# A change to a kernel

A Trainium2 kernel in raw Bass. Each change is traced through the code before it is run; then its result is given, and at the end why.

## The inputs

From the reference program:

~~~python
D_MODEL = 1024
BATCH = 1
SEQ = 512
DEPTH = 2
GRID_W = 64
CTX_LEN = 256
N_Q_HEADS = 8
N_KV_HEADS = 2
Q_PER_KV = N_Q_HEADS // N_KV_HEADS
HEAD_DIM = 64
WINDOW = 128
ATTN_BLOCK = WINDOW
ROPE_THETA = 10000.0
FNET_GROUPS = 4
FNET_GROUP_DIM = 128
ATTN_WIDTH = N_Q_HEADS * HEAD_DIM
KV_WIDTH = N_KV_HEADS * HEAD_DIM
FNET_WIDTH = FNET_GROUPS * FNET_GROUP_DIM
AB_IN_WIDTH = ATTN_WIDTH + 2 * KV_WIDTH + FNET_WIDTH
AB_OUT_WIDTH = ATTN_WIDTH + FNET_WIDTH
SGU_GROUPS = 8
SGU_GROUP_DIM = 128
SGU_WIDTH = SGU_GROUPS * SGU_GROUP_DIM
SGU_CHUNK = 128
PEER_HEADS = 8
PEER_NKEYS = 128
PEER_TOPK = 16
PEER_KEY_DIM = 256
PEER_EXPERTS = PEER_NKEYS * PEER_NKEYS
PEER_BLOCK = 128
N_MOD = 6
N_EVEN = (DEPTH + 1) // 2
N_ODD = DEPTH // 2
RMS_EPS = 1e-6
NEG_INF = -1e30
kernel_name = "hybrid_dit_swa_fnet_sgu_peer"
_drawn_inputs = setup_inputs
def setup_inputs(seed: int = 0) -> dict:
    key = jax.random.key(seed)
    ks = jax.random.split(key, 21)
    D = D_MODEL
    def nrm(k, shape, s):
        return jax.random.normal(k, shape, jnp.float32) * s
    return {
        "x": nrm(ks[0], (BATCH, SEQ, D), 1.0),
        "c": nrm(ks[1], (BATCH, D), 1.0),
        "ctx": nrm(ks[2], (BATCH, CTX_LEN, D), 1.0),
        "c_ctx": nrm(ks[3], (D,), 1.0),
        "ada_w": nrm(ks[4], (DEPTH, D, N_MOD * D), 0.3 * D ** -0.5),
        "ada_b": nrm(ks[5], (DEPTH, N_MOD * D), 0.02),
        "norm_mix_w": 1.0 + nrm(ks[6], (DEPTH, D), 0.02),
        "norm_ffn_w": 1.0 + nrm(ks[7], (DEPTH, D), 0.02),
        "ab_w_in": nrm(ks[8], (N_EVEN, D, AB_IN_WIDTH), D ** -0.5),
        "ab_w_out": nrm(ks[9], (N_EVEN, AB_OUT_WIDTH, D), AB_OUT_WIDTH ** -0.5),
        "attn_sink": nrm(ks[10], (N_EVEN, N_Q_HEADS), 0.5),
        "gs_w_in": nrm(ks[11], (N_ODD, D, 2 * SGU_WIDTH), D ** -0.5),
        "gs_norm_w": 1.0 + nrm(ks[12], (N_ODD, SGU_WIDTH), 0.02),
        "gs_w_s": nrm(ks[13], (N_ODD, SGU_GROUPS, SGU_CHUNK, SGU_CHUNK), SGU_CHUNK ** -0.5),
        "gs_b_s": 1.0 + nrm(ks[14], (N_ODD, SGU_GROUPS, SGU_CHUNK), 0.1),
        "gs_w_out": nrm(ks[15], (N_ODD, SGU_WIDTH, D), SGU_WIDTH ** -0.5),
        "peer_w_q": nrm(ks[16], (DEPTH, D, PEER_HEADS * PEER_KEY_DIM), D ** -0.5),
        "peer_keys": nrm(ks[17], (DEPTH, PEER_HEADS, 2, PEER_NKEYS, PEER_KEY_DIM // 2), (PEER_KEY_DIM // 2) ** -0.5),
        "peer_u": nrm(ks[18], (DEPTH, PEER_EXPERTS, D), D ** -0.5),
        "peer_v": nrm(ks[19], (DEPTH, PEER_EXPERTS, D), 1.0),
        "norm_out_w": 1.0 + nrm(ks[20], (D,), 0.02),
    }
def setup_inputs(seed=0):
    import zlib
    import numpy as np
    out = dict(_drawn_inputs(seed))
    spreads = {}
    factors = {'ctx': 3.51,
     'c_ctx': 2.764,
     'norm_mix_w': 5.601,
     'attn_sink': 8.0,
     'gs_norm_w': 8.0,
     'gs_b_s': 3.606,
     'norm_out_w': 2.95}
    for name, (base, spread) in spreads.items():
        noise = np.random.default_rng([zlib.crc32(name.encode()), seed]).standard_normal(out[name].shape)
        drawn = base * np.exp(spread * noise) if base else spread * noise
        out[name] = __import__('jax').numpy.asarray(drawn.astype(out[name].dtype))
    for name, factor in factors.items():
        out[name] = (out[name] * factor).astype(out[name].dtype)
    return out
~~~

## The kernel

This version passes the check below. Parts that the changes do not touch are left out, as marked.

~~~python
from contextlib import ExitStack
import numpy as np
import concourse.bass as bass
from concourse import mybir
F32 = mybir.dt.float32
F32R = mybir.dt.float32r
BF16 = mybir.dt.bfloat16
U32 = mybir.dt.uint32
ALU = mybir.AluOpType
ACT = mybir.ActivationFunctionType
AX = mybir.AxisListType
P = 128
D = 1024
KD = D // P
SEQ = 512
NB = SEQ // P
CTX = 256
NCB = CTX // P
DEPTH = 2
N_MOD = 6
HEADS, KV_HEADS, HEAD_DIM = 8, 2, 64
Q_PER_KV = HEADS // KV_HEADS
SCALE = HEAD_DIM ** -0.5
# ... lines 24 to 27 left out
PH, NKEYS, TOPK = 8, 128, 16
HS = 2 * PH
HK = PH * TOPK
TG = 8
FETCHED = 2
# ... lines 33 to 39 left out
SH_M, SC_M, G_M, SH_F, SC_F, G_F = range(N_MOD)
ROW_C, ROW_CCTX, ROW_MIX, ROW_FFN, ROW_OUT, ROW_SGU = 0, 8, 16, 32, 48, 56
SMALL_ROWS = 64
ADA_ROWS = N_MOD * KD
class Lay:
    def __init__(self, nc, tag, at, size):
        self.nc, self.tag, self.at, self.end = nc, tag, at, at + size
    def sb(self, name, shape, dt=F32):
        size = mybir.dt.size(dt)
        for n in shape[1:]:
            size *= n
        got = self.nc.alloc_sbuf_tensor_at(f"{self.tag}_{name}", shape, dt, offset=self.at)
        self.at += -(-size // 32) * 32
        assert self.at <= self.end, (name, self.at, self.end)
        return got
class Room:
# ... lines 56 to 66 left out
    def sb(self, name, shape, dt=F32):
        return self.stack.enter_context(self.nc.sbuf_tensor(f"{self.tag}_{name}", shape, dt))
    def ps(self, name, shape, dt=F32):
        return self.stack.enter_context(self.nc.psum_tensor(f"{self.tag}_{name}", shape, dt))
    def sem(self, name):
        self.sems.append(self.nc.alloc_semaphore(f"{self.tag}_{name}"))
        return self.sems[-1]
# ... lines 74 to 82 left out
def three_passes(nc, out, w_hi, w_lo, x_hi, x_lo, first, last):
    nc.tensor.matmul(out, w_hi, x_hi, start=first, stop=False)
    nc.tensor.matmul(out, w_hi, x_lo, start=False, stop=False)
    return nc.tensor.matmul(out, w_lo, x_hi, start=False, stop=last)
class Modulations:
# ... lines 88 to 92 left out
        self.nc, self.tiles, self.ada = nc, t["ada_tiles"], ada
        self.cond = room.sb("cond", [P, KD, self.COL])
        self.pick = room.sb("pick", [P, 2])
        self.bias = room.sb("bias", [P, DEPTH * ADA_ROWS])
# ... lines 97 to 99 left out
        self.s_in = [room.sem(f"vector_in{j}") for j in range(2)]
        self.s_mm, self.s_flat, self.s_taken = (room.sem(n) for n in ("vector_mm", "vector_flat", "vector_taken"))
# ... lines 102 to 138 left out
    def take_vector(self, dve, v):
        dve.wait_ge(self.s_mm, self.STEPS * v + 3)
        at = slice(v * KD, (v + 1) * KD)
# ... lines 142 to 145 left out
def front_phase(nc, t, xT, small, ident, ones, eps, iota, hi, lo, ring, mods, kvcT, mixT, mod,
                split_at, mix_at):
    TILES, ROPED, KV = 6 + FG, 5, 4
    with Room(nc, "front") as r:
# ... lines 150 to 160 left out
        S = 4
        scaled = [r.sb(f"scaled{j}", [P, SEQ]) for j in range(S)]
        modded = [r.sb(f"modded{j}", [P, SEQ]) for j in range(S)]
        w_hi = [r.sb(f"w_hi{j}", [P, KD, P], F32R) for j in range(2)]
        w_lo = [r.sb(f"w_lo{j}", [P, KD, P], F32R) for j in range(2)]
# ... lines 166 to 175 left out
        s_square, s_pair, s_sum, s_std, s_rstd, s_gain, s_low = (
            r.sem(x) for x in ("square", "pair", "sum", "std", "rstd", "gain", "low"))
# ... lines 178 to 180 left out
        s_hi, s_lo, s_mm, s_out, s_kv, s_kept = (
            r.sem(x) for x in ("w_hi", "w_lo", "multiplied", "taken", "kv", "kv_taken"))
# ... lines 183 to 214 left out
        def _(pe):
# ... lines 216 to 221 left out
            def total(square, ps, n, first):
# ... lines 223 to 267 left out
        def _(act):
# ... lines 269 to 272 left out
            def flatten(v):
                if v >= 1:
                    act.wait_ge(mods.s_mm, mods.STEPS * v)
                for h in range(2):
                    act.wait_ge(mods.s_mm, mods.STEPS * v + h + 1)
                    act.activation(mods.flat[:, h * 512:(h + 1) * 512], bank[2 * v + h][:, :],
                                   ACT.Copy).then_inc(mods.s_flat, 1)
            def split_hi(m):
                act.wait_ge(s_w[m % 2], 16 * (m // 2 + 1))
                if m >= 2:
                    act.wait_ge(s_mm, m - 1)
                act.activation(w_hi[m % 2][:, :, :], ring[m % 2][:, :, :], ACT.Copy).then_inc(s_hi, 1)
            def take(m):
                act.wait_ge(s_kv if KV <= m < KV + 2 else s_mm, m - KV + 1 if KV <= m < KV + 2 else m + 1)
                act.activation(mixT[:, m, :], out[m % 2][:, :], ACT.Copy).then_inc(s_out, 1)
            def context(k):
                act.wait_ge(s_c_scaled, k + 1)
                act.activation(c_hi[:, k, :], scaled[k % S][:, 0:CTX], ACT.Identity,
                               bias=mod(0, SH_M, 1)[:, k:k + 1]).then_inc(s_c_moved, 1)
# ... lines 292 to 294 left out
            act.wait_ge(s_sum, 1)
            act.activation(x_rstd[:, :], out[0][:, :], ACT.Sqrt, bias=eps[:, 0:1], scale=1.0 / D).then_inc(s_std, 1)
# ... lines 297 to 300 left out
            act.wait_ge(s_sum, 2)
            act.activation(c_rstd[:, :], out[1][:, 0:CTX], ACT.Sqrt, bias=eps[:, 0:1], scale=1.0 / D).then_inc(s_std, 1)
            flatten(1)
            split_hi(0)
            for k in range(KD):
# ... lines 306 to 309 left out
                act.activation(hi[:, k, :], scaled[k % S][:, :], ACT.Identity,
                               bias=mod(0, SH_M)[:, k:k + 1]).then_inc(s_x_moved, 1)
            split_hi(1)
            for m in range(TILES):
# ... lines 314 to 319 left out
                if KV <= m < KV + 2:
                    act.wait_ge(s_mm, m + 1)
                    act.activation(kvcT[:, m - KV, :], kv[m - KV], ACT.Copy).then_inc(s_kept, 1)
        @block.vector
        def _(dve):
            nc.vector.memset(mods.cond[:, :, :], 0.0).then_inc(s_clear, 1)
            nc.vector.memset(ones[:, :], 1.0).then_inc(s_set, 1)
            nc.vector.memset(eps[:, :], EPS).then_inc(s_set, 1)
            dve.wait_ge(s_turn, 1)
            nc.vector.tensor_copy(small[:, :], turned[:, 0:SMALL_ROWS]).then_inc(s_col, 1)
            nc.vector.tensor_copy(mods.bias[:, :], turned[:, P:P + 96]).then_inc(s_col, 1)
# ... lines 331 to 333 left out
            def pairs(square, first):
                for i in range(KD // 2):
                    dve.wait_ge(s_square, first + 2 * i + 2)
                    nc.vector.tensor_tensor(square[:, 2 * i, :], square[:, 2 * i, :], square[:, 2 * i + 1, :],
                                            ALU.add).then_inc(s_pair, 1)
            def split_lo(m):
                dve.wait_ge(s_hi, m + 1)
                nc.vector.tensor_tensor(w_lo[m % 2][:, :, :], ring[m % 2][:, :, :], f32(w_hi[m % 2][:, :, :]),
                                        ALU.subtract).then_inc(s_lo, 1)
# ... lines 343 to 351 left out
            nc.vector.tensor_scalar(x_gain[:, :], mod(0, SC_M), 1.0, None, ALU.add).then_inc(s_gain, 1)
            nc.vector.tensor_scalar(c_gain[:, :], mod(0, SC_M, 1), 1.0, None, ALU.add).then_inc(s_gain, 1)
            weight = small[:, ROW_MIX:ROW_MIX + KD]
            dve.wait_ge(s_gain, 2)
            nc.vector.tensor_tensor(x_gain[:, :], x_gain[:, :], weight, ALU.mult).then_inc(s_gain, 1)
            nc.vector.tensor_tensor(c_gain[:, :], c_gain[:, :], weight, ALU.mult).then_inc(s_gain, 1)
            dve.wait_ge(s_rstd, 2)
            dve.wait_ge(s_gain, 4)
            for k in range(KD):
                if k >= S:
                    dve.wait_ge(s_x_moved, k - S + 1)
                nc.vector.scalar_tensor_tensor(out=scaled[k % S][:, :], in0=xT[:, k, :], scalar=x_gain[:, k:k + 1],
                                               in1=x_rstd[:, :], op0=ALU.mult, op1=ALU.mult).then_inc(s_x_scaled, 1)
                if k == 1:
                    split_lo(0)
            def context(k):
# ... lines 368 to 371 left out
                nc.vector.scalar_tensor_tensor(out=scaled[k % S][:, 0:CTX], in0=ctxT[:, k, :],
                                               scalar=c_gain[:, k:k + 1], in1=c_rstd[:, :], op0=ALU.mult,
                                               op1=ALU.mult).then_inc(s_c_scaled, 1)
            def context_low(k):
                dve.wait_ge(s_c_moved, k + 1)
                nc.vector.scalar_tensor_tensor(out=c_lo[:, k, :], in0=scaled[k % S][:, 0:CTX],
                                               scalar=mod(0, SH_M, 1)[:, k:k + 1], in1=f32(c_hi[:, k, :]),
                                               op0=ALU.add, op1=ALU.subtract).then_inc(s_c_low, 1)
            def rope(m):
# ... lines 381 to 383 left out
                nc.vector.tensor_tensor(spun[m % 2][:, :], bank[m % 2][:, :], sin[:, :], ALU.mult).then_inc(s_sin, 1)
                nc.vector.tensor_tensor(mixT[:, m, :], mixT[:, m, :], cos[:, :], ALU.mult).then_inc(s_cos, 1)
                dve.wait_ge(s_sin, m + 1)
                dve.wait_ge(s_cos, m + 1)
                nc.vector.tensor_tensor(mixT[:, m, :], mixT[:, m, :], spun[m % 2][:, :], ALU.add).then_inc(s_add, 1)
            split_lo(1)
            context(0)
            context(1)
            for m in range(2, TILES):
# ... lines 393 to 398 left out
                split_lo(m)
# ... lines 400 to 402 left out
def final_phase(nc, src, weight, ones, eps, plain, out):
    with Room(nc, "nout") as r:
        square = r.sb("square", [P, KD, SEQ])
        rstd = r.sb("rstd", [P, SEQ])
        total = r.ps("total", [P, 512])
        s_sq, s_pair, s_sum, s_std, s_rstd, s_n = (r.sem(x) for x in ("sq", "pair", "sum", "std", "rstd", "normed"))
        s_out = r.sem("written")
        block = r.block()
        @block.sync
        def _(sp):
            for k in range(0, KD, 2):
                sp.wait_ge(s_n, k + 2)
                sp.dma_start(out[:, k:k + 2, :], plain[:, k:k + 2, :]).then_inc(s_out, 16)
            sp.wait_ge(s_out, 16 * KD // 2)
        @block.tensor
        def _(pe):
            for i in range(KD // 2):
                pe.wait_ge(s_pair, i + 1)
                mm = nc.tensor.matmul(total[:, :], ones[:, :], square[:, 2 * i, :],
                                      start=(i == 0), stop=(i == KD // 2 - 1))
            mm.then_inc(s_sum, 1)
        @block.scalar
        def _(act):
            for k in range(KD):
                act.activation(square[:, k, :], src[:, k, :], ACT.Square).then_inc(s_sq, 1)
            act.wait_ge(s_sum, 1)
            act.activation(rstd[:, :], total[:, :], ACT.Sqrt, bias=eps[:, 0:1], scale=1.0 / D).then_inc(s_std, 1)
        @block.vector
        def _(dve):
            for i in range(KD // 2):
                dve.wait_ge(s_sq, 2 * i + 2)
                nc.vector.tensor_tensor(square[:, 2 * i, :], square[:, 2 * i, :], square[:, 2 * i + 1, :],
                                        ALU.add).then_inc(s_pair, 1)
            dve.wait_ge(s_std, 1)
            nc.vector.reciprocal(rstd[:, :], rstd[:, :]).then_inc(s_rstd, 1)
            dve.wait_ge(s_rstd, 1)
# ... lines 439 to 445 stand in the diff
        gain = r.sb("gain", [P, KD])
        S = 4
        scaled = [r.sb(f"scaled{j}", [P, SEQ]) for j in range(S)]
# ... lines 449 to 468 stand in the diff
        def _(pool):
            for k in range(KD):
                pool.wait_ge(s_moved, k + 1)
                nc.gpsimd.tensor_tensor(lo[:, k, :], modded[k % S][:, :], f32(hi[:, k, :]),
# ... lines 473 to 500 stand in the diff
                act.wait_ge(s_in[j], q * 16 + 16)
                act.wait_ge(s_mm, q * 2 + j + 1)
# ... lines 503 to 515 stand in the diff
                    act.wait_ge(s_low, k - S + 1)
# ... lines 517 to 523 stand in the diff
            for j in range(2):
                take(tiles // 2 - 1, j)
# ... lines 526 to 553 stand in the diff
    with Room(nc, "attn") as r:
        mask = r.sb("mask", [P, 2, P])
        sink = r.sb("sink", [P, HEADS])
        v = r.sb("v", [P, NB + NCB, P])
        s_sb = [r.sb(f"scores{j}", [P, KEYS]) for j in range(2)]
        prob = [r.sb(f"prob{j}", [P, KEYS]) for j in range(2)]
        pT = [r.sb(f"probT{j}", [P, KEYS // P, Q_PER_KV, P]) for j in range(2)]
        stat = r.sb("stat", [P, 2, 8])
        ps_s = [r.ps(f"ps_s{j}", [P, 2, 512]) for j in range(2)]
        ps_t = r.ps("ps_t", [P, 2, 512])
        ps_o = r.ps("ps_o", [P, 512])
        names = ("in", "vt", "v", "s", "sc", "ctx", "mx", "nm", "exp", "den", "rec", "norm", "tr", "pt", "pv",
                 "ohi", "olo", "dft")
        q = {x: r.sem(x) for x in names}
        block = r.block()
        units = [(n, g, j) for n in range(NB) for j in range(Q_PER_KV) for g in range(KV_HEADS)]
# ... lines 570 to 574 left out
        def _(sp):
# ... lines 576 to 581 left out
            for v in range(mods.FIRST + 2, mods.COUNT):
                sp.wait_ge(mods.s_mm, mods.STEPS * (v - 2) + 2)
# ... lines 584 to 586 left out
        def _(pe):
            for b in range(NB + NCB):
                src = vT[:, b * P:(b + 1) * P] if b < NB else vcT[:, (b - NB) * P:(b - NB + 1) * P]
                mm = nc.tensor.transpose(ps_t[:, b // 4, (b % 4) * P:(b % 4 + 1) * P], src, ident[:, :])
# ... lines 591 to 604 left out
            def turn(u):
# ... lines 606 to 612 left out
                for b in range(blocks):
                    mm = nc.tensor.transpose(ps_t[:, b // 4, (b % 4) * P:(b % 4 + 1) * P],
                                             prob[u % 2][:, b * P:(b + 1) * P], ident[:, :])
# ... lines 616 to 653 left out
        def _(act):
# ... lines 655 to 660 left out
            def exponentials(u):
# ... lines 662 to 668 left out
                act.activation(prob[u % 2][:, 0:c + CTX], s_sb[u % 2][:, 0:c + CTX], ACT.Exp, bias=st[:, 1:2],
                               scale=SCALE, accum_out=st[:, 2:3]).then_inc(q["exp"], 1)
                act.activation(st[:, 3:4], sink[:, h:h + 1], ACT.Exp, bias=st[:, 1:2]).then_inc(q["exp"], 1)
# ... lines 672 to 685 left out
        def _(dve):
# ... lines 687 to 691 left out
            def low_half(n):
                dve.wait_ge(q["ohi"], n + 1)
                nc.vector.tensor_tensor(lo[:, 0:Q_PER_KV, n * P:(n + 1) * P],
                                        ps_o[:, :].rearrange("p (j n) -> p j n", n=P),
                                        f32(hi[:, 0:Q_PER_KV, n * P:(n + 1) * P]), ALU.subtract).then_inc(q["olo"], 1)
            def front(u):
# ... lines 698 to 704 left out
                for i, (b, side) in enumerate(spans(n)):
# ... lines 706 to 708 left out
                    else:
                        last = nc.vector.tensor_tensor(s_sb[u % 2][:, part], ps_s[u % 2][:, 0, part], mask[:, side, :],
# ... lines 711 to 714 left out
                dve.sem_inc(q["sc"], 1)
# ... lines 716 to 744 left out
def fourier_phase(nc, t, fT, tables, hi, lo, ring):
    with Room(nc, "fft") as r:
# ... lines 747 to 750 left out
        s_a, s_mid, s_y, s_hi, s_lo = (r.sem(x) for x in ("a", "mid", "y", "hi", "lo"))
# ... lines 752 to 796 left out
def sgu_phase(nc, t, zT, small, ident, eps, hi, lo, ring):
    with Room(nc, "sgu") as r:
# ... lines 799 to 801 left out
        square = r.sb("square", [P, D])
# ... lines 803 to 834 left out
        def _(act):
            for b in range(NB):
# ... lines 837 to 841 left out
                act.activation(stat[:, b, 1:2], stat[:, b, 0:1], ACT.Sqrt, bias=eps[:, 0:1],
                               scale=1.0 / D).then_inc(q["std"], 1)
# ... lines 844 to 847 left out
        def _(dve):
# ... lines 849 to 860 left out
            def low(g):
                dve.wait_ge(q["hi"], g + 1)
                nc.vector.tensor_tensor(lo[:, g, :], prod[g % 2][:, :], f32(hi[:, g, :]), ALU.subtract).then_inc(q["lo"], 1)
            for g in range(SGU_G):
# ... lines 865 to 867 left out
                nc.vector.scalar_tensor_tensor(
# ... lines 869 to 871 left out
                    op0=ALU.mult, op1=ALU.add).then_inc(q["sv"], 1)
                dve.wait_ge(q["sv"], g + 1)
                if g >= 2:
                    dve.wait_ge(q["lo"], g - 1)
                nc.vector.tensor_tensor(prod[g % 2][:, :], gated[g % 2][:, :, :].rearrange("p b n -> p (b n)"),
                                        zT[:, g, :], ALU.mult).then_inc(q["pr"], 1)
# ... lines 878 to 882 left out
        self.of, self.turn, self.before = [], [], []
# ... lines 884 to 891 left out
class Experts:
    def __init__(self, nc, room, l, split_at):
        half = NKEYS * P * 4
        at = -(-nc.sbuf_base // 32) * 32
# ... lines 896 to 900 left out
        self.w_hi = [asks.sb(f"w_hi{j}", [P, KD, P], F32R) for j in range(3)]
        self.w_lo = [asks.sb(f"w_lo{j}", [P, KD, P], F32R) for j in range(3)]
# ... lines 903 to 913 left out
        self.square = norms.sb("square", [P, KD, SEQ])
        self.rstd = norms.sb("rstd", [P, SEQ])
        self.gain = norms.sb("gain", [P, KD])
# ... lines 917 to 941 left out
        self.ring = spare.sb("ring", [P, KD, P])
# ... lines 943 to 945 left out
def peer_phase(nc, t, l, out_w, out_gate, xT, x_dram, hi, lo, ring, both, norm, ident, iota, one, gate, q):
    with Room(nc, f"exp{l}") as r:
        hs, hd = both[:, 0, :, :], both[:, 1, :, :]
        ones, eps, norm_weight, norm_shift, norm_scale = norm
        DB = NB - FETCHED
        GROUPS = P // TG
        SLOTS = 2 * FETCHED * HK
# ... lines 953 to 988 left out
        asked = [ring[0], ring[1], q.third]
        raw = [ring[0], ring[1], q.ring]
# ... lines 991 to 995 left out
        spans = [(0, SLOTS)] * 4 + [(FIRST_ROWS, SLOTS)]
# ... lines 997 to 999 left out
        spans += [(HK + 2, HALF), (HK + 14, SLOTS)]
        rows += [x[:, :] for x in q.late]
        spans += [(NEAR, SLOTS)] * len(q.late)
        plan = Rows(SLOTS, spans)
# ... lines 1004 to 1009 left out
        outs = r.ps("out", [P, 2, 512])
        dn = r.ps("down", [P, KD, DENSE])
        ps_t = r.ps("ps_t", [P, 2, 512])
        ps_g = [dn[:, 4 * j:4 * j + 4, :].rearrange("p m n -> p (m n)").rearrange("p (k n) -> p k n", k=TG)
                for j in range(2)]
        query = [dn[:, 2 * j:2 * j + 2, :].rearrange("p m n -> p (m n)") for j in range(2)]
        later = [dn[:, 4 + 2 * j, 0:NKEYS] for j in range(2)]
        turned = [outs[:, :, :].rearrange("p j n -> p (j n)"), dn[:, 4:8, :].rearrange("p m n -> p (m n)")]
        scores = [ps_t[:, j, 0:LATER * NKEYS].rearrange("p (b n) -> p b n", n=NKEYS) for j in range(2)]
        total = ps_t[:, 1, :]
        s_taken = r.sem("taken")
        s_square, s_pair, s_sum, s_std, s_rstd, s_gain, s_scaled, s_moved, s_low, s_later_score = (
            r.sem(x) for x in ("square", "pair", "sum", "std", "rstd", "gain", "scaled", "moved", "low", "later_scored"))
        s_w = [r.sem(f"w_in{j}") for j in range(len(asked))]
        s_keys, s_spill, s_rows, s_hi, s_lo, s_asked, s_q, s_score, s_held, s_top, s_later = (
            r.sem(x) for x in ("keys_in", "spilled", "turned_rows", "hi", "lo", "asked", "query", "scored", "later_held",
# ... lines 1026 to 1032 stand in the diff
        s_share = r.sem("shares_known")
        s_d, s_less, s_exp, s_pack, s_apart, s_hot, s_eidx, s_used, s_gelu, s_wt, s_spread, s_post, s_res = (
            r.sem(x) for x in ("chain", "less", "exp", "packed", "apart", "hot", "experts_known", "row_used",
                               "dots_activated", "row_weights", "gates_spread", "acts_spread", "residual_added"))
        block = r.block()
        @block.sync
        def _(sp):
            w = [out_w[i] for i in range(KD)] + [t["w_peer_q"][l][m] for m in range(HS)]
            for i in range(2):
                sp.sem_inc(s_w[i], 16)
            sp.dma_start(asked[2][:, :, :], w[2]).then_inc(s_w[2], 16)
            sp.dma_start(q.keys[:, :, :], t["keysT"][l]).then_inc(s_keys, 16)
            sp.dma_start(q.iota_ak[:, :, :], t["iota_ak"]).then_inc(s_spill, 16)
            for i in range(3, ITEMS):
                sp.wait_ge(s_lo, i - 2)
                sp.dma_start(asked[i % 3][:, :, :], w[i]).then_inc(s_w[i % 3], 16)
                if i == KD + 2:
                    sp.wait_ge(s_taken, KD)
                    sp.dma_start(x_dram, xT[:, :, :]).then_inc(s_spill, 16)
            v_dram = t["peer_v"].rearrange("(c p) d -> c p d", p=P)
            for c in range(2 * NKEYS):
                if c < 2:
                    sp.wait_ge(s_lo, ITEMS - 2 + c)
                elif c == 2:
                    sp.wait_ge(s_asked, ITEMS)
                else:
                    sp.wait_ge(s_mm, c - R + 1)
                if c < NKEYS:
                    sp.dma_start(raw[c % R][:, :, :], t["uT"][l][c]).then_inc(s_in[c % R], 16)
# ... lines 1062 to 1067 stand in the diff
                pool.wait_ge(s_hi, m + 1)
                nc.gpsimd.tensor_tensor(q.w_lo[m % 3][:, :, :], asked[m % 3][:, :, :], f32(q.w_hi[m % 3][:, :, :]),
                                        ALU.subtract).then_inc(s_lo, 1)
            def fetch(n):
                b, k = (n % HALF) // HK, n % HK
                if n == 0:
                    pool.wait_ge(s_spill, 32)
                    pool.wait_ge(s_eidx, 1)
                elif n == 2 * TOPK:
                    pool.wait_ge(s_eidx, 2)
                elif n == 4 * TOPK:
                    pool.wait_ge(s_eidx, 3)
                elif n == HK:
                    pool.wait_ge(s_eidx, 4)
                j = plan.of[n]
                if plan.before[n] >= 0:
                    pool.wait_ge(s_used, plan.before[n] + 1)
# ... lines 1085 to 1088 left out
                elif j == OWN:
                    pool.wait_ge(s_used, HK)
# ... lines 1091 to 1094 left out
                nc.gpsimd.indirect_dma_start(
                    out=rows[j], out_offset=None, in_=t["u_rows"] if n < HALF else t["peer_v"],
                    in_offset=bass.IndirectOffsetOnAxis(ap=q.eidx[:, b, k:k + 1], axis=0)).then_inc(s_row[j], 16)
            def low(k):
                pool.wait_ge(s_moved, k + 1)
                nc.gpsimd.tensor_tensor(lo[:, k, :].rearrange("p (b n) -> p b n", b=2), both[:, :, k, :],
                                        f32(hi[:, k, :]).rearrange("p (b n) -> p b n", b=2),
                                        ALU.subtract).then_inc(s_low, 1)
            pool.wait_ge(s_lo, 2)
            for i in range(2, KD + 2):
                split_lo(i)
            for k in range(KD):
                low(k)
            for m in range(2, HS):
                split_lo(KD + m)
# ... lines 1110 to 1112 left out
            for n in range(FIRST_ROWS, SLOTS):
                fetch(n)
        @block.tensor
        def _(pe):
            def project(i):
                pe.wait_ge(s_lo, i + 1)
                if i >= 2:
                    pe.wait_ge(s_taken, i - 1)
                for k in range(KD):
                    mm = three_passes(nc, query[i % 2], q.w_hi[i % 3][:, k, :], q.w_lo[i % 3][:, k, :],
                                      hi[:, k, :], lo[:, k, :], k == 0, k == KD - 1)
                mm.then_inc(s_asked, 1)
            def sum_pair(j):
                pe.wait_ge(s_pair, j + 1)
                nc.tensor.matmul(total, ones[:, :], q.square[:, 2 * j, :], start=(j == 0), stop=False)
# ... lines 1128 to 1134 left out
            mm.then_inc(s_sum, 1)
            def ask(m):
                i = KD + m
                pe.wait_ge(s_lo, i + 1)
# ... lines 1139 to 1181 left out
            def up(c):
                pe.wait_ge(s_in[c % R], 16 * (c // R + 1))
# ... lines 1184 to 1188 left out
                mm.then_inc(s_mm, 1)
# ... lines 1190 to 1204 left out
            def down(c):
                at = NKEYS + c
                pe.wait_ge(s_in[at % R], 16 * (at // R + 1))
# ... lines 1208 to 1212 left out
                mm.then_inc(s_mm, 1)
# ... lines 1214 to 1223 left out
            pe.wait_ge(s_act, NKEYS)
            for b in range(FETCHED):
                pe.wait_ge(s_used, HALF + (b + 1) * HK)
# ... lines 1227 to 1231 left out
        def _(act):
            def split_hi(m):
                act.wait_ge(s_w[m % 3], 16 * (m // 3 + 1))
                if m >= 3:
                    act.wait_ge(s_asked, m - 2)
                act.activation(q.w_hi[m % 3][:, :, :], asked[m % 3][:, :, :], ACT.Copy).then_inc(s_hi, 1)
# ... lines 1238 to 1249 left out
            for k in range(KD):
                act.wait_ge(s_scaled, k + 1)
                act.activation(both[:, :, k, :], q.scaled[k % 4][:, :, :], ACT.Identity, bias=norm_shift[:, k:k + 1])
                act.activation(hi[:, k, :].rearrange("p (b n) -> p b n", b=2), q.scaled[k % 4][:, :, :], ACT.Identity,
                               bias=norm_shift[:, k:k + 1]).then_inc(s_moved, 1)
# ... lines 1255 to 1298 left out
            def one_hots(g, half):
# ... lines 1300 to 1305 left out
                for side in range(2):
                    for k in range(TG // 2):
                        act.activation(heavy[:, side, k, :], iota[:, :, 0], ACT.Abs, scale=2.0,
                                       bias=q.index[:, b, side, first + k:first + k + 1]).then_inc(s_apart, 1)
                for k in range(TG // 2):
                    act.wait_ge(s_apart, h * TG + k + 1)
                    act.activation(heavy[:, 0, k, :], heavy[:, 0, k, :], ACT.Relu,
                                   bias=q.share[:, b, 0, first + k:first + k + 1],
                                   scale=q.share[:, b, 1, first + k:first + k + 1])
                act.wait_ge(s_apart, (h + 1) * TG)
                act.activation(heavy[:, 1, :, :], heavy[:, 1, :, :], ACT.Relu, bias=one[:, 0:1],
                               scale=-1.0).then_inc(s_hot, 1)
# ... lines 1318 to 1350 left out
        def _(dve):
# ... lines 1352 to 1402 left out
            def route(b, step, heads=(0, PH)):
# ... lines 1404 to 1426 left out
                elif step in (2, 5):
# ... lines 1428 to 1430 left out
                    if step == 5:
                        last = nc.vector.tensor_tensor(q.less[:, ORDER.index(b) % 2, hs_of, :], q.best[:, hs_of, :],
# ... lines 1433 to 1458 left out
                elif step < 22:
                    side, part = (step - 10) // 6, (step - 10) % 6
                    if part == 0:
                        at = q.place[:, side, ks].rearrange("p (h k) -> p h k", k=TOPK)
# ... lines 1463 to 1479 left out
                elif b < FETCHED:
# ... lines 1481 to 1484 left out
                    nc.vector.tensor_single_scalar(q.eidx[:, b, ks], q.parts[:, 0, ks], float(l * NKEYS * NKEYS),
                                                   ALU.add).then_inc(s_eidx, 1)
            def softmax(b):
# ... lines 1488 to 1494 left out
                last = nc.vector.tensor_tensor(to.rearrange("p (h k) -> p h k", k=TOPK), less,
# ... lines 1496 to 1500 left out
            def columns(b):
                dve.wait_ge(s_turn, b - FETCHED + 1)
                at = ps_t[:, 0, 0:2 * P].rearrange("p (c n) -> p c n", n=P)
                mark(nc.vector.tensor_scalar(q.index[:, b - FETCHED, :, :], at, -2.0, None, ALU.mult))
                mark(nc.vector.tensor_copy(q.share[:, b - FETCHED, 0, :], ps_t[:, 0, 2 * P:3 * P]))
                nc.vector.tensor_scalar(q.share[:, b - FETCHED, 1, :], ps_t[:, 0, 2 * P:3 * P], -1.0, None,
                                        ALU.mult).then_inc(s_share, 1)
            def spread(g):
# ... lines 1509 to 1512 left out
                nc.vector.tensor_tensor(cut, cut, ps_g[g % 2][:, :, 0:c].rearrange("p k n -> p n k"),
                                        ALU.mult).then_inc(s_spread, 1)
            def post(p):
# ... lines 1516 to 1518 left out
                if n1 == P:
                    cut = gates[:, :, pair, :].rearrange("p b c n -> p b (c n)")
                    last = nc.vector.tensor_tensor(cut, cut, held[:, :, :, :].rearrange("p b c n -> p b (c n)"), ALU.mult)
                else:
                    cut = gates[:, 0, pair, 0:n0]
                    last = nc.vector.tensor_tensor(cut, cut, held[:, 0, :, 0:n0], ALU.mult)
                    if n1 > 0:
                        cut = gates[:, 1, pair, 0:n1]
                        last = nc.vector.tensor_tensor(cut, cut, held[:, 1, :, 0:n1], ALU.mult)
                last.then_inc(s_post, 1)
            def slot(i):
                b, k = (i % HALF) // HK, i % HK
                row = rows[plan.of[i]]
                if i >= HALF and k == 0:
                    dve.wait_ge(s_gelu, b + 1)
                    settled()
                    nc.vector.tensor_tensor(q.dots[:, b, :], q.dots[:, b, :], q.prob[:, b, :],
                                            ALU.mult).then_inc(s_wt, 1)
                    dve.wait_ge(s_wt, b + 1)
                dve.wait_ge(s_row[plan.of[i]], 16 * (plan.turn[i] + 1))
                if i < HALF:
                    nc.vector.tensor_tensor_reduce(out=row, in0=row, in1=own[:, b, :], scale=1.0, scalar=0.0,
                                                   op0=ALU.mult, op1=ALU.add,
                                                   accum_out=q.dots[:, b, k:k + 1]).then_inc(s_used, 1)
                elif k == 0:
                    nc.vector.tensor_scalar(acc[:, b, :], row, q.dots[:, b, 0:1], None, ALU.mult).then_inc(s_used, 1)
                else:
                    dve.wait_ge(s_used, i)
                    nc.vector.scalar_tensor_tensor(out=acc[:, b, :], in0=row, scalar=q.dots[:, b, k:k + 1],
                                                   in1=acc[:, b, :], op0=ALU.mult, op1=ALU.add).then_inc(s_used, 1)
            for i in range(2):
                dve.wait_ge(s_hi, i + 1)
                nc.vector.tensor_tensor(q.w_lo[i][:, :, :], asked[i][:, :, :], f32(q.w_hi[i][:, :, :]),
                                        ALU.subtract).then_inc(s_lo, 1)
            for i in range(KD):
                dve.wait_ge(s_asked, i + 1)
                nc.vector.scalar_tensor_tensor(out=xT[:, i, :], in0=query[i % 2], scalar=out_gate[:, i:i + 1],
                                               in1=xT[:, i, :], op0=ALU.mult, op1=ALU.add).then_inc(s_taken, 1)
                if i in (2, 4, 6):
                    j = i // 2 - 1
                    dve.wait_ge(s_square, 2 * j + 2)
                    nc.vector.tensor_tensor(q.square[:, 2 * j, :], q.square[:, 2 * j, :], q.square[:, 2 * j + 1, :],
                                            ALU.add).then_inc(s_pair, 1)
            nc.vector.tensor_scalar(q.gain[:, :], norm_scale, 1.0, None, ALU.add).then_inc(s_gain, 1)
            dve.wait_ge(s_gain, 1)
            nc.vector.tensor_tensor(q.gain[:, :], q.gain[:, :], norm_weight, ALU.mult).then_inc(s_gain, 1)
            dve.wait_ge(s_std, 1)
            nc.vector.reciprocal(q.rstd[:, :], q.rstd[:, :]).then_inc(s_rstd, 1)
            dve.wait_ge(s_rstd, 1)
            dve.wait_ge(s_gain, 2)
            for k in range(KD):
# ... lines 1570 to 1573 left out
                nc.vector.scalar_tensor_tensor(out=q.scaled[k % 4][:, :, :].rearrange("p b n -> p (b n)"),
                                               in0=xT[:, k, :], scalar=q.gain[:, k:k + 1], in1=q.rstd[:, :],
                                               op0=ALU.mult, op1=ALU.mult).then_inc(s_scaled, 1)
# ... lines 1577 to 1588 left out
            for i in range(SHIFT, SLOTS):
# ... lines 1590 to 1598 left out
                if i == max(COLUMNS_AT):
                    settled()
                    dve.sem_inc(s_routed, 1)
# ... lines 1602 to 1605 left out
            dve.wait_ge(s_used, SLOTS)
            dve.wait_ge(s_back, 32)
            dve.wait_ge(s_mm, 2 * NKEYS)
            for m in range(KD):
                nc.vector.scalar_tensor_tensor(out=xT[:, m, PICKED:SEQ], in0=dn[:, m, :], scalar=gate[:, m:m + 1],
                                               in1=q.back[:, m, :], op0=ALU.mult, op1=ALU.add
                                               ).then_inc(s_res, 1)
            for b in range(FETCHED):
                dve.wait_ge(s_accT, b + 1)
                sums = (outs if b == 0 else ps_t)[:, :, :].rearrange("p j n -> p (j n)")
                at = slice(b * P, (b + 1) * P)
                for m in range(KD):
                    nc.vector.scalar_tensor_tensor(out=xT[:, m, at], in0=sums[:, m * P:(m + 1) * P],
                                                   scalar=gate[:, m:m + 1], in1=hd[:, m, at],
                                                   op0=ALU.mult, op1=ALU.add).then_inc(s_res, 1)
def program(nc, t, out):
    x_dram = nc.dram_tensor("stream", (P, KD, SEQ), F32, kind="Internal").ap()
    with Room(nc, "all") as r:
        xT = r.sb("xT", [P, KD, SEQ])
        split_at = -(-nc.sbuf_base // 32) * 32
        hi = r.sb("h_hi", [P, KD, SEQ], F32R)
        lo = r.sb("h_lo", [P, KD, SEQ], F32R)
        small = r.sb("small", [P, SMALL_ROWS])
        ada = r.sb("ada", [P, 2, DEPTH * ADA_ROWS])
        ident = r.sb("ident", [P, P])
        ones = r.sb("ones", [P, P])
        eps = r.sb("eps", [P, 1])
        iota_b = r.sb("iota_b", [P, NKEYS, 2], BF16)
        ring = [r.sb(f"ring{j}", [P, KD, P]) for j in range(2)]
# ... lines 1635 to 1640 stand in the diff
            mix_at = -(-nc.sbuf_base // 32) * 32
            mixT = m0.sb("mixT", [P, 6 + FG, SEQ])
            front_phase(nc, t, xT, small, ident, ones, eps, iota_b, hi, lo, ring, mods, kvcT, mixT, mod,
                        split_at, mix_at)
            tables = (m0.sb("chan", [P, 2 * P]), m0.sb("seq_c", [P, NB, SEQ]), m0.sb("seq_s", [P, NB, SEQ]))
            attention_phase(nc, t, mixT, kvcT[:, 0, :], mixT[:, 5, :], kvcT[:, 1, :], ident, hi, lo, tables, mods)
            fourier_phase(nc, t, mixT[:, 6:6 + FG, :], tables, hi, lo, ring)
        for l in range(DEPTH):
            if l == 1:
# ... lines 1650 to 1659 stand in the diff
                q = Experts(nc, pr, l, split_at)
                peer_phase(nc, t, l, t["w_gs_out" if l else "w_ab_out"], mod(l, G_M), xT, x_dram, hi, lo, ring, both,
                           (ones, eps, ffn_w, mod(l, SH_F), mod(l, SC_F)), ident, iota_b, ones, mod(l, G_F), q)
        with Room(nc, "final") as fr:
            y = fr.sb("y", [P, KD, SEQ])
            final_phase(nc, xT, small[:, ROW_OUT:ROW_OUT + KD], ones, eps, y, out)
def tiles_of(w):
    k, n = w.shape
    return w.reshape(k // P, P, n // P, P).transpose(2, 1, 0, 3)
def channels_first(x):
    return x.reshape(x.shape[0], KD, P).transpose(2, 1, 0)
def constants():
    half = HEAD_DIM // 2
    inv = np.float32(THETA) ** (-np.arange(0, half, 2, dtype=np.float32) / half)
    tok = np.arange(SEQ)
    row = (tok // GRID_W).astype(np.float32)[:, None] * inv
    col = (tok % GRID_W).astype(np.float32)[:, None] * inv
    cos, sin, swap = np.zeros((P, SEQ)), np.zeros((P, SEQ)), np.zeros((P, P))
# ... lines 1678 to 1690 left out
    cn, sn = dft(SEQ)
    blocks = lambda a: a.reshape(NB, P, SEQ).transpose(1, 0, 2)
# ... lines 1693 to 1697 left out
    out["iota_ak"] = np.broadcast_to(np.arange(TOPK)[None, :, None], (P, TOPK, TOPK)).astype(mybir.dt.np(BF16))
    out["iota_b"] = np.broadcast_to(np.arange(NKEYS)[None, :, None], (P, NKEYS, 2)).astype(mybir.dt.np(BF16))
    return out
def kernel(**inputs):
# ... lines 1702 to 1712 left out
    arrays = {
        "xT": channels_first(a["x"][0]), "ctxT": channels_first(a["ctx"][0]),
        "small_rows": np.concatenate(rows).reshape(SMALL_ROWS, P),
        "ada_b_rows": a["ada_b"].reshape(DEPTH * ADA_ROWS, P),
        "ada_tiles": a["ada_w"].reshape(DEPTH, KD, P, N_MOD, D).transpose(0, 3, 2, 1, 4).reshape(-1, P, KD, D),
        "w_in": tiles_of(w_in), "w_ab_out": tiles_of(w_out),
        "w_gs_in": tiles_of(a["gs_w_in"][0]), "w_gs_out": tiles_of(a["gs_w_out"][0]),
# ... lines 1720 to 1722 left out
        "keysT": a["peer_keys"].reshape(DEPTH, HS, NKEYS, P).transpose(0, 3, 1, 2),
        "uT": a["peer_u"].reshape(DEPTH, NKEYS, NKEYS, KD, P).transpose(0, 1, 4, 3, 2),
# ... lines 1725 to 1737 left out
~~~

## The check

Each version is built for the chip and then run in the instruction-level simulator with its race detector on. The run must end, and the outputs must be finite and agree with the reference within bounds. A version can fail by a data race, a semaphore race, a deadlock, NaN or inf, wrong values, a read of memory that it has not written, or a refusal by the build. The simulator fills memory that was never written with NaN and refuses most reads of bytes that still belong to an earlier tile.

## Change 1, to the kernel above

~~~diff
--- before.py
+++ after.py
@@ -439,7 +439,7 @@
             for k in range(KD):
                 nc.vector.scalar_tensor_tensor(out=plain[:, k, :], in0=src[:, k, :], scalar=weight[:, k:k + 1],
                                                in1=rstd[:, :], op0=ALU.mult, op1=ALU.mult).then_inc(s_n, 1)
-def entry_phase(nc, tag, ring, w, tiles, src, weight, shift, scale, hi, lo, ones, eps, take_act):
+def entry_phase(nc, tag, ring, w, tiles, src, weight, shift_pair, scale, hi, lo, ones, eps, take_act):
     with Room(nc, tag) as r:
         square = r.sb("square", [P, KD, SEQ])
         rstd = r.sb("rstd", [P, SEQ])
@@ -449,20 +449,29 @@
         modded = [r.sb(f"modded{j}", [P, SEQ]) for j in range(S)]
         w_hi = [r.sb(f"w_hi{j}", [P, KD, P], F32R) for j in range(2)]
         w_lo = [r.sb(f"w_lo{j}", [P, KD, P], F32R) for j in range(2)]
+        weighed = [r.sb(f"weighed{j}", [P, KD, P]) for j in range(2)]
+        raised = [r.sb(f"raised{j}", [P, SEQ]) for j in range(2)]
+        moved = r.sb("moved", [P, 2, 2])
         out = [r.ps(f"out{j}", [P, 512]) for j in range(2)]
         total = r.ps("total", [P, 512])
+        shifted = [r.ps(f"shifted{j}", [P, 512]) for j in range(2)]
+        shift = shift_pair[:, 0, :]
         s_in = [r.sem(f"in{j}") for j in range(2)]
         s_square, s_pair, s_sum, s_std, s_rstd, s_gain, s_scaled, s_moved, s_low = (
             r.sem(x) for x in ("square", "pair", "sum", "std", "rstd", "gain", "scaled", "moved", "low"))
         s_hi, s_lo, s_mm, s_out = (r.sem(x) for x in ("hi", "lo", "multiplied", "taken"))
+        s_weighed, s_raised = r.sem("weighed"), r.sem("raised")
         block = r.block()
         @block.sync
         def _(sp):
             for j in range(2):
-                sp.dma_start(ring[j][:, :, :], w[j]).then_inc(s_in[j], 16)
-            with sp.Fori(1, tiles // 2) as it:
+                sp.sem_inc(s_in[j], 16)
+            for j in range(2):
+                sp.wait_ge(s_mm, 2 + j + 1)
+                sp.dma_start(ring[j][:, :, :], w[2 + j]).then_inc(s_in[j], 16)
+            with sp.Fori(2, tiles // 2) as it:
                 for j in range(2):
-                    sp.wait_ge(s_lo, it * 2 + j - 1)
+                    sp.wait_ge(s_lo, it * 2 + j - 3)
                     sp.dma_start(ring[j][:, :, :], w[bass.ds(it * 2 + j, 1)].rearrange("o p k n -> (o p) k n")
                                  ).then_inc(s_in[j], 16)
         @block.gpsimd
@@ -473,28 +482,41 @@
                                         ALU.subtract).then_inc(s_low, 1)
         @block.tensor
         def _(pe):
-            for i in range(KD // 2):
-                pe.wait_ge(s_pair, i + 1)
-                mm = nc.tensor.matmul(total[:, :], ones[:, :], square[:, 2 * i, :], start=(i == 0),
-                                      stop=(i == KD // 2 - 1))
-            mm.then_inc(s_sum, 1)
+            def sums():
+                for i in range(KD // 2):
+                    pe.wait_ge(s_pair, i + 1)
+                    mm = nc.tensor.matmul(total[:, :], ones[:, :], square[:, 2 * i, :], start=(i == 0),
+                                          stop=(i == KD // 2 - 1))
+                mm.then_inc(s_sum, 1)
             pe.sem_inc(s_mm, 2)
             for j in range(2):
+                pe.wait_ge(s_weighed, j + 1)
+                for k in range(KD):
+                    nc.tensor.matmul(out[j][:, :], weighed[j][:, k, :], src[:, k, :], start=(k == 0), stop=(k == KD - 1))
+                    mm = nc.tensor.matmul(shifted[j][:, 0:2], ring[j][:, k, :], shift_pair[:, :, k], start=(k == 0),
+                                          stop=(k == KD - 1))
+                    if j == 0 and k == 3:
+                        sums()
+                mm.then_inc(s_mm, 1)
+            def tile(n, j):
+                for k in range(KD):
+                    mm = three_passes(nc, out[j][:, :], w_hi[j][:, k, :], w_lo[j][:, k, :], hi[:, k, :], lo[:, k, :],
+                                      k == 0, k == KD - 1)
+                mm.then_inc(s_mm, 1)
+            for j in range(2):
                 pe.wait_ge(s_lo, j + 1)
+                pe.wait_ge(s_raised, j + 1)
                 for k in range(KD):
                     if j == 0:
                         pe.wait_ge(s_low, k + 1)
                     mm = three_passes(nc, out[j][:, :], w_hi[j][:, k, :], w_lo[j][:, k, :], hi[:, k, :], lo[:, k, :],
                                       k == 0, k == KD - 1)
                 mm.then_inc(s_mm, 1)
-            with pe.Fori(1, tiles // 2) as it:
+            with pe.Fori(2, tiles // 2) as it:
                 for j in range(2):
-                    pe.wait_ge(s_lo, it * 2 + j + 1)
+                    pe.wait_ge(s_lo, it * 2 + j - 1)
                     pe.wait_ge(s_out, it * 2 + j - 1)
-                    for k in range(KD):
-                        mm = three_passes(nc, out[j][:, :], w_hi[j][:, k, :], w_lo[j][:, k, :], hi[:, k, :], lo[:, k, :],
-                                          k == 0, k == KD - 1)
-                    mm.then_inc(s_mm, 1)
+                    tile(it, j)
         @block.scalar
         def _(act):
             def split_hi(q, j):
@@ -503,13 +525,11 @@
                 act.activation(w_hi[j][:, :, :], ring[j][:, :, :], ACT.Copy).then_inc(s_hi, 1)
             def take(q, j):
                 act.wait_ge(s_mm, q * 2 + j + 3)
-                take_act(q * 2 + j, out[j][:, :]).then_inc(s_out, 1)
+                take_act(q * 2 + j, out[j][:, :], None).then_inc(s_out, 1)
             for k in range(KD):
                 act.activation(square[:, k, :], src[:, k, :], ACT.Square).then_inc(s_square, 1)
-            split_hi(0, 0)
             act.wait_ge(s_sum, 1)
             act.activation(rstd[:, :], total[:, :], ACT.Sqrt, bias=eps[:, 0:1], scale=1.0 / D).then_inc(s_std, 1)
-            split_hi(0, 1)
             for k in range(KD):
                 act.wait_ge(s_scaled, k + 1)
                 if k >= S:
@@ -517,7 +537,13 @@
                 act.activation(modded[k % S][:, :], scaled[k % S][:, :], ACT.Identity, bias=shift[:, k:k + 1])
                 act.activation(hi[:, k, :], scaled[k % S][:, :], ACT.Identity,
                                bias=shift[:, k:k + 1]).then_inc(s_moved, 1)
-            with act.Fori(0, tiles // 2 - 1) as it:
+                if k == 3:
+                    split_hi(1, 0)
+            split_hi(1, 1)
+            for j in range(2):
+                act.wait_ge(s_raised, j + 1)
+                take_act(j, raised[j][:, :], moved[:, j, 0:1]).then_inc(s_out, 1)
+            with act.Fori(1, tiles // 2 - 1) as it:
                 for j in range(2):
                     take(it, j)
                     split_hi(it + 1, j)
@@ -526,28 +552,42 @@
         @block.vector
         def _(dve):
             def split_lo(q, j):
-                dve.wait_ge(s_hi, q * 2 + j + 1)
+                dve.wait_ge(s_hi, q * 2 + j - 1)
                 nc.vector.tensor_tensor(w_lo[j][:, :, :], ring[j][:, :, :], f32(w_hi[j][:, :, :]),
                                         ALU.subtract).then_inc(s_lo, 1)
+            def weigh(j):
+                dve.wait_ge(s_in[j], 16)
+                nc.vector.tensor_tensor(weighed[j][:, :, :], ring[j][:, :, :],
+                                        gain[:, :].unsqueeze(2).broadcast_to([P, KD, P]), ALU.mult).then_inc(s_weighed, 1)
+            def raise_ahead(j):
+                dve.wait_ge(s_mm, 2 + j + 1)
+                nc.vector.tensor_copy(moved[:, j, :], shifted[j][:, 0:2])
+                nc.vector.tensor_tensor(raised[j][:, :], out[j][:, :], rstd[:, :], ALU.mult).then_inc(s_raised, 1)
+            nc.vector.tensor_scalar(gain[:, :], scale, 1.0, None, ALU.add).then_inc(s_gain, 1)
+            dve.wait_ge(s_gain, 1)
+            nc.vector.tensor_tensor(gain[:, :], gain[:, :], weight, ALU.mult).then_inc(s_gain, 1)
+            dve.wait_ge(s_gain, 2)
+            weigh(0)
             for i in range(KD // 2):
                 dve.wait_ge(s_square, 2 * i + 2)
                 nc.vector.tensor_tensor(square[:, 2 * i, :], square[:, 2 * i, :], square[:, 2 * i + 1, :],
                                         ALU.add).then_inc(s_pair, 1)
-            nc.vector.tensor_scalar(gain[:, :], scale, 1.0, None, ALU.add).then_inc(s_gain, 1)
-            dve.wait_ge(s_gain, 1)
-            nc.vector.tensor_tensor(gain[:, :], gain[:, :], weight, ALU.mult).then_inc(s_gain, 1)
-            split_lo(0, 0)
+            weigh(1)
             dve.wait_ge(s_std, 1)
             nc.vector.reciprocal(rstd[:, :], rstd[:, :]).then_inc(s_rstd, 1)
             dve.wait_ge(s_rstd, 1)
-            dve.wait_ge(s_gain, 2)
             for k in range(KD):
                 if k >= S:
                     dve.wait_ge(s_moved, k - S + 1)
                 nc.vector.scalar_tensor_tensor(out=scaled[k % S][:, :], in0=src[:, k, :], scalar=gain[:, k:k + 1],
                                                in1=rstd[:, :], op0=ALU.mult, op1=ALU.mult).then_inc(s_scaled, 1)
-            split_lo(0, 1)
-            with dve.Fori(0, tiles // 2 - 1) as it:
+                if k == 3:
+                    raise_ahead(0)
+                if k == 6:
+                    split_lo(1, 0)
+            raise_ahead(1)
+            split_lo(1, 1)
+            with dve.Fori(1, tiles // 2 - 1) as it:
                 for j in range(2):
                     split_lo(it + 1, j)
 def attention_phase(nc, t, qkT, kcT, vT, vcT, ident, hi, lo, tables, mods):
@@ -1026,7 +1066,7 @@
                                "top", "later_top"))
         s_in = [r.sem(f"in{j}") for j in range(R)]
         s_row = [r.sem(f"row_in{j}") for j in range(len(rows))]
-        s_back = r.sem("stream_back")
+        s_back, s_next = r.sem("stream_back"), r.sem("next_in")
         s_mm, s_act, s_halves, s_gev, s_turn, s_accT = (
             r.sem(x) for x in ("multiplied", "activated", "half_groups_multiplied", "gates_taken", "turned", "sums_turned"))
         s_routed, s_own = r.sem("routed"), r.sem("own_rows")
@@ -1062,6 +1102,12 @@
                 else:
                     sp.dma_start(raw[c % R][:, :, :].rearrange("p k n -> p (k n)"),
                                  v_dram[l * NKEYS + c - NKEYS]).then_inc(s_in[c % R], 16)
+            if l + 1 < DEPTH:
+                sp.wait_ge(s_mm, 2 * NKEYS)
+                sp.wait_ge(s_used, SLOTS - 8)
+                for j in range(2):
+                    sp.dma_start(ring[j][:, :, :], t["w_gs_in"][j]).then_inc(s_next, 16)
+                sp.wait_ge(s_next, 32)
         @block.gpsimd
         def _(pool):
             def split_lo(m):
@@ -1635,6 +1681,9 @@
         def mod(l, which, cond=0):
             at = (l * N_MOD + which) * KD
             return ada[:, cond, at:at + KD]
+        def shifts(l, which):
+            at = (l * N_MOD + which) * KD
+            return ada[:, :, at:at + KD]
         with Room(nc, "mix0") as m0:
             kvcT = m0.sb("kvcT", [P, 2, CTX])
             mods = Modulations(nc, m0, t, ada)
@@ -1650,10 +1699,11 @@
                 with Room(nc, "mix1") as m1:
                     zT = m1.sb("zT", [P, 2 * KD, SEQ])
                     entry_phase(nc, "gsin", ring, t["w_gs_in"], 2 * KD, xT, small[:, ROW_MIX + KD:ROW_MIX + 2 * KD],
-                                mod(1, SH_M), mod(1, SC_M), hi, lo, ones, eps,
-                                take_act=lambda k, ps: nc.scalar.activation(
-                                    zT[:, bass.ds(k, 1), :].rearrange("p o n -> p (o n)"), ps, ACT.Gelu_apprx_tanh))
-                    sgu_phase(nc, t, zT, small, ident, eps, hi, lo, ring)
+                                shifts(1, SH_M), mod(1, SC_M), hi, lo, ones, eps,
+                                take_act=lambda k, ps, bias: nc.scalar.activation(
+                                zT[:, bass.ds(k, 1), :].rearrange("p o n -> p (o n)"), ps, ACT.Gelu_apprx_tanh,
+                                bias=0.0 if bias is None else bias))
+                sgu_phase(nc, t, zT, small, ident, eps, hi, lo, ring)
             ffn_w = small[:, ROW_FFN + l * KD:ROW_FFN + (l + 1) * KD]
             with Room(nc, f"peer{l}") as pr:
                 both = pr.sb("both", [P, 2, KD, PICKED])
~~~

### Trace

1. Hunks in order.
   - `entry_phase` takes `shift_pair`.
   - New SBUF tiles `weighed` (2 × 4 KiB), `raised` (2 × 2 KiB) and `moved`; new PSUM `shifted` (2 banks); new semaphores `s_weighed` and `s_raised`.
   - sync no longer loads tiles 0 and 1. It credits `s_in`, loads tiles 2 and 3, and its loop starts at 2.
   - tensor adds raw fp32 products for tiles 0 and 1, with `sums()` inside the first.
   - scalar moves its splits to q = 1 and takes tiles 0 and 1 from `raised`.
   - vector adds `weigh` and `raise_ahead`.
   - `peer_phase` of layer 0 prefetches `w_gs_in[0..1]` into `ring`, counted by `s_next`.
   - `program` gains `shifts`, the `take_act` lambda takes a bias, and the `sgu_phase` call changes its indentation.

2. Arithmetic of the shortcut. Is tile j still W^T(x·gain·rstd + shift)? `weighed[j]` is ring·gain per input channel, and the product with `src` is multiplied by `rstd`, which depends only on the token. `ones` sums over all partitions, so `rstd` is the same on every partition, and `raised` is right. `shifted[j][:, 0:2]` is W^T times both conditions' shifts; column 0 is condition 0, and `moved[:, j, 0:1]` enters the activation as a per-partition bias. The values agree.

3. Ring counts, first trips. `sp.sem_inc(s_in[j], 16)` stands for the prefetched tiles, so `weigh(j)` passes at 16. sync waits `s_mm` at 3 and 4 before loading tiles 2 and 3. PE credits 2, then the last `shifted` matmul of j = 0 makes 3 and that of j = 1 makes 4. Those matmuls read `ring[j]` last and wait on `s_weighed`, so `weigh` has finished too. The overwrite is ordered. `split_hi(1, 0)` waits 32 on `s_in[0]` and 3 on `s_mm`; both are met.

4. Middle and last trips.
   - At it = 2, j = 0, sync waits `s_lo` ≥ 1, which is `split_lo(1, 0)`. That split waited on `s_hi`, so both readers of `ring[0]` are done.
   - `split_hi(2, 0)` waits `s_mm` ≥ 5, the end of tile 2, before `w_hi[0]` is replaced.
   - PE at it = 2, j = 0 waits `s_lo` ≥ 3 and `s_out` ≥ 3. The takes give 1 and 2 for tiles 0 and 1, and 3 for tile 2.
   - With 16 tiles the last trip is it = 7: tile 15 waits `s_lo` ≥ 14, and seven pairs of splits make 14. The final take waits `s_mm` ≥ 18 = 2 + 16.
   
   The counts close.

5. Could the new order deadlock? Vector runs gain, `weigh(0)`, pairs, `weigh(1)`, then waits `s_std`. PE enters `sums()` after k = 3 of j = 0, needing only the pairs, which need only ACT's squares. ACT issues Sqrt on `s_sum`. At k = 3 vector waits `s_mm` ≥ 3, which needs no further vector work. At k = 6 `split_lo(1, 0)` waits `s_hi` ≥ 1; ACT reaches it after `s_scaled` 4. `raise_ahead(1)` needs `s_mm` 4, met after `weigh(1)`. Nothing circular remains.

6. PSUM. `out`, `total` and `shifted` are five separate banks. The interleaved groups `out[0]`, `shifted[0]` and `total` each start in their own bank, so no `first_mm` clears another group's bits. The Trainium skill (PSUM page) limits that clearing to one bank. Vector reads `out[j]` and `shifted[j]` only after `s_mm`, and PE restarts `out[j]` only after `s_raised`. Each `raise_ahead` takes one PSUM tensor input per instruction, which the same page allows.

7. Does ACT read `moved` before it lands? The copy has no increment, but the following vector op has, and ACT waits on that. The Trainium skill calls the VectorE queue strict FIFO, with the next op not starting until the pipe empties, so `s_raised` follows the copy.

8. Prefetch in `peer_phase`. sync waits `s_mm` ≥ 256, after every up and down product reading `raw[0]` and `raw[1]`, and `s_used` ≥ SLOTS − 8. Whether a row of the last eight slots lies in `ring` is decided in left-out lines (`rows` and `spans`). `sp.wait_ge(s_next, 32)` is the full count of two DMAs, so the data has landed before the phase ends.

9. Space in `entry_phase`. Phase tiles are roughly 62 KiB, `zT` 32 KiB and the program's residents about 60 KiB, well below 208 KiB.

10. `sgu_phase` call. Before, it stood inside `with Room(nc, "mix1") as m1:`, at the depth of `entry_phase`. Now `sgu_phase(nc, t, zT, ...)` stands at the depth of the `with` itself. `zT = m1.sb("zT", [P, 2 * KD, SEQ])` enters its allocation on the room's stack, so leaving the room gives back its 32 KiB. Is anything else holding those bytes? `zT` is only a Python handle after that.

11. What takes the bytes? `with Room(nc, "sgu") as r` opens next and allocates from the same base: tiles from left-out lines, then `square = r.sb("square", [P, D])`, besides `stat`, `gated` and `prod`. `gated[g % 2]` and `prod[g % 2]` hold 512 fp32 each per partition, so four of them are 8 KiB, and `square` adds 4 KiB. At least 12 KiB of the old `zT` lies beneath sgu tiles, starting at its lowest byte, that is `zT[:, 0, :]` onward.

12. Is `zT` read after those writes? Yes: `nc.vector.tensor_tensor(prod[g % 2][:, :], gated..., zT[:, g, :], ALU.mult)` runs for all g after the statistics and the gating. At g = 0 it reads bytes 0 to 2047 of the old `zT`, where the first sgu tile lies; at g = 1, bytes 2048 to 4095; each later g takes the next 2 KiB. Those bytes now belong to sgu tiles, and a stale name reads them. No line re-creates or copies `zT`. The layout makes this happen on every schedule. The exact tile met at each g depends on left-out allocations.

13. Weighing. The reworked entry pipeline closes in every count. The released `zT` is certain: its bytes hold other tiles' data or unwritten tiles when sgu reads them. An unordered write over a `zT` read would be reported as a race, and a finite result would be wrong, but the ownership fault underlies both. The forecast is a refused read of bytes belonging to another tile, with a race as the next candidate.

Verdict before the run: it reads memory that it has not written, or goes out of bounds (chance of passing: 4 in 100).

### Result

The version failed with a data race.

~~~text
RaceCondition: Single-core race (core 0)
WRITE(sgu_square) without proper synchronization with prior op READ(mix1_zT) which is PE instruction #4261, but this WRITE is only synchronized with PE instructions through #4256.
Prior Instruction I-14273 :  PE Matmult out=[dt.float32@sgu_ps_t1_set+512:[[1024, 128], [1, 128]]] in=[dt.float32@all_ident_set:[[128, 128], [1, 128]], dt.float32@mix1_zT_set+6272:[[8192, 128], [1, 128]]] start_tensor_calc=True stop_tensor_calc=True is_transpose=True tile_size=(128, 128) tile_position=(0, 0) 
Current Instruction I-14338 : ACT Activation wait:S[sgu_v]>=1 out=[dt.float32@sgu_square_set:[[1024, 128], [1, 1024]], dt.float32@sgu_stat_set:[[16, 128], [1, 1]]] in=[dt.float32@sgu_v0_set:[[1024, 128], [1, 1024]], 0, 1, 0] func=ActivationFunctionType.Square  update:S[sgu_sq]++1
~~~

## Trying a fix

Step 10 found it, and steps 11 and 13 named `square` and the race: `sgu_square`, written by ACT I-14338, lies on the released `mix1_zT`, which PE #4261 (I-14273) still reads. ACT is ordered only through PE #4256. `zT` must stay allocated throughout `sgu_phase`.

~~~diff
--- before.py
+++ after.py
@@ -1704,5 +1704,5 @@
                                 zT[:, bass.ds(k, 1), :].rearrange("p o n -> p (o n)"), ps, ACT.Gelu_apprx_tanh,
                                 bias=0.0 if bias is None else bias))
-                sgu_phase(nc, t, zT, small, ident, eps, hi, lo, ring)
+                    sgu_phase(nc, t, zT, small, ident, eps, hi, lo, ring)
             ffn_w = small[:, ROW_FFN + l * KD:ROW_FFN + (l + 1) * KD]
             with Room(nc, f"peer{l}") as pr:
~~~

With the call back inside `m1`, the sgu tiles are allocated above `zT`, as in the passing kernel, so the reported overlap cannot occur. The space total in that phase returns to the earlier one. The run had already got through the reworked entry and the prefetch into `ring` without a report. What could remain hidden is a wrong value from the unsplit products of tiles 0 and 1, or a later race; both look unlikely. Chance of passing: 91 in 100.

The patched version passed the check.

The run confirms that returning the one call to `m1` removes the reported race and that nothing else fails the check; the patched version was not run on a chip. The patch cures the fault, because `zT` again owns its bytes while `sgu_phase` reads them. It adds no wait and gives up no part of the shortcut or the prefetch. Those hunks passed together, so neither is proven alone.

## Why change 1 failed

The rule, from the code and the message: a tile's bytes are free once its room closes, and the writes of a later tile there must be ordered after every read and write of the old one. Before the change, the call stood inside `m1`, which kept the bytes apart.

A chip would be harmed: the tiles share physical SBUF. Even a lucky order would leave later reads, such as `zT[:, g, :]`, finding any overlaid bytes replaced.

The trace in hindsight. Steps 10 to 12 reached the cause, but step 13 ranked its symptom wrongly. It assumed that the refusal of foreign bytes fires on a read through the old name. Until an sgu tile is written, those bytes still hold `zT`'s data, so the first conflicting event is a new tile's write, which the race detector judges against earlier `zT` reads.

Step 12 took `zT[:, g, :]` on the vector engine as the read that matters. The message shows an earlier one, a PE transpose in the second half of `zT` (element 6272 lies in channel tile 12). Its lines are left out, so this pair could not be read from the print. That new tiles may take the bytes while an engine still reads them was visible, and it should have put a race first among the candidates.

Step 7 overclaims where it has the next op not starting until the pipe empties. The Trainium skill's VectorE page says that the DRAIN is no data-visibility fence and that a next op that is not held starts earlier; that `s_raised` follows the copy into `moved` rests on the strict FIFO. The patched version keeps that access.

To carry over. When a change moves a call across a `with` that owns a tile passed to it, check the tile's lifetime. If new tiles take its bytes, look first for their writes on one engine unordered with old-name reads on another, and then for old-name reads that come after those writes.
